# A change to a kernel

A Trainium2 kernel in Tile for eight cores. Each change is traced through the code before it is run; then its result is given, and at the end why.

## The inputs

From the reference program:

~~~python
D_MODEL = 1024
BATCH = 1
SEQ = 2048
DEPTH = 1
GRID_W = 64
CTX_LEN = 256
N_HEADS = 16
N_KV_HEADS = 4
HEAD_DIM = D_MODEL // N_HEADS
Q_GROUP = N_HEADS // N_KV_HEADS
WINDOW = 128
BLOCK = 128
ROPE_THETA = 10000.0
N_POOL_GROUPS = 4
POOL_WINDOWS = (2, 4, 8, 16)
POOL_WIDTH = D_MODEL // 2
POOL_GROUP_DIM = POOL_WIDTH // N_POOL_GROUPS
Q_WIDTH = N_HEADS * HEAD_DIM
KV_WIDTH = N_KV_HEADS * HEAD_DIM
N_BRANCHES = 2
GATE_WIDTH = N_BRANCHES * D_MODEL
IN_WIDTH = Q_WIDTH + 2 * KV_WIDTH + POOL_WIDTH + GATE_WIDTH
D_FF = 4 * D_MODEL
N_MOD = 6
ALPHA = (2.0 * DEPTH) ** 0.25
BETA = (8.0 * DEPTH) ** -0.25
LN_EPS = 1e-6
NEG_INF = -1e30
kernel_name = "hybrid_pool_swa_dit_block"
_first_inputs = setup_float32
_narrow_inputs = setup_float32
~~~

The reference program's inputs, by name, type and shape, before any split over the cores:

~~~text
x: bfloat16 [1, 2048, 1024]
c: bfloat16 [1, 1024]
ctx: bfloat16 [1, 256, 1024]
c_ctx: bfloat16 [1024]
w_ada: bfloat16 [1, 1024, 6144]
b_ada: bfloat16 [1, 6144]
w_in: bfloat16 [1, 1024, 4096]
w_attn_branch: bfloat16 [1, 1024, 1024]
w_pool: bfloat16 [1, 4, 128, 256]
pool_scale: bfloat16 [1, 1024]
attn_sink: bfloat16 [1, 16]
w_out: bfloat16 [1, 1024, 1024]
ln1_g: bfloat16 [1, 1024]
ln1_b: bfloat16 [1, 1024]
w_mlp_in: bfloat16 [1, 1024, 4096]
w_mlp_out: bfloat16 [1, 4096, 1024]
ln2_g: bfloat16 [1, 1024]
ln2_b: bfloat16 [1, 1024]
~~~

## The kernel

This version passes the check below.

~~~python
import math
import ml_dtypes
import numpy as np
import concourse.bass as bass
from concourse import mybir
from concourse.libnrt import PhysicalAddress, get_dma_mask_from_physical, logical_to_physical_core_id
F32 = mybir.dt.float32
BF = mybir.dt.bfloat16
ACT = mybir.ActivationFunctionType
OP = mybir.AluOpType
ET = mybir.EngineType
D = 1024
ALPHA = 2.0 ** 0.25
EPS = 1e-6
NC = 8
ROWS = 256
GROUPS = [list(range(NC))]
def input_shard_spec():
    return {}
def _tables():
    bf = ml_dtypes.bfloat16
    d = np.arange(128) % 64
    half, dd = d // 32, d % 32
    inv = 1.0 / (10000.0 ** ((dd % 16) / 16.0))
    sign = np.where(dd < 16, -1.0, 1.0)
    cs = np.zeros((NC, 128, 2, ROWS), np.float64)
    for p in range(NC):
        pos = np.arange(ROWS) + p * ROWS
        coord = np.where(half[:, None] == 0, (pos // 64)[None], (pos % 64)[None])
        ang = coord * inv[:, None]
        cs[p, :, 0] = np.cos(ang)
        cs[p, :, 1] = np.sin(ang) * sign[:, None]
    sq = np.zeros((128, 2, 128))
    sq[:, 0] = np.eye(128)
    partner = np.where(dd < 16, np.arange(128) + 16, np.arange(128) - 16)
    sq[partner, 1, np.arange(128)] = 1.0
    j, i = np.arange(128)[:, None], np.arange(128)[None]
    mk = np.zeros((NC, 128, 2, 2, 128))
    mk[:, :, :, 0] = (j >= i)[None, :, None]
    mk[:, :, :, 1] = (j <= i)[None, :, None]
    mk[0, :, 0, 0] = 0.0
    mk[NC - 1, :, 1, 1] = 0.0
    ic = np.zeros((NC, 4, ROWS))
    t = np.arange(2048)
    for g, w in enumerate((2, 4, 8, 16)):
        cnt = np.clip(t + w // 2, 0, 2048) - np.clip(t - w // 2, 0, 2048)
        ic[:, g] = (1.0 / cnt).reshape(NC, ROWS)
    fl = np.ones((NC, 2))
    fl[0, 0] = 0.0
    fl[NC - 1, 1] = 0.0
    one = np.zeros((NC, 2, 128))
    one[4:, 0] = 1.0
    one[4:6, 1] = 1.0
    return dict(
        cs=cs.astype(bf), sq=sq.astype(bf), mk=mk.astype(bf), ic=ic.astype(bf),
        fl=fl.astype(np.float32), one=one.astype(bf),
    )
def kernel(tc, ins, outs):
    nc = tc.nc
    out = outs[0]
    T = {k: nc.inline_tensor(v, name="tbl_" + k) for k, v in _tables().items()}
    pid = nc.sync.partition_id()
    x, ctx = ins["x"], ins["ctx"]
    xt = x[0].rearrange("(n p) d -> n p d", p=128)
    w_ada, w_in = ins["w_ada"][0], ins["w_in"][0]
    w_ab, w_pool, w_out = ins["w_attn_branch"][0], ins["w_pool"][0], ins["w_out"][0]
    w1, w2 = ins["w_mlp_in"][0], ins["w_mlp_out"][0]
    from contextlib import ExitStack
    es = ExitStack()
    with es:
        const = es.enter_context(tc.sbuf_pool(name="const", bufs=1))
        ring = es.enter_context(tc.sbuf_pool(name="ring", bufs=10))
        small = es.enter_context(tc.sbuf_pool(name="small", bufs=4))
        mid = es.enter_context(tc.sbuf_pool(name="mid", bufs=1))
        psum = es.enter_context(tc.psum_pool(name="psum", bufs=4))
        psz = es.enter_context(tc.psum_pool(name="psz", bufs=1))
        def acc(name="acc"):
            return psum.tile([128, 512], F32, name=name, tag="acc")
        cT = const.tile([128, 8, 2], BF, name="cT")
        nc.scalar.dma_start(out=cT[:, :, 0], in_=ins["c"][0].rearrange("(p j) -> p j", j=8))
        nc.scalar.dma_start(out=cT[:, :, 1], in_=ins["c_ctx"].rearrange("(p j) -> p j", j=8))
        wa_v = w_ada.rearrange("(p j) n -> p j n", j=8)
        x_own = const.tile([128, 2, D], BF, name="x_own")
        nc.sync.dma_start(out=x_own[:], in_=x[0, bass.ds(pid * ROWS, ROWS), :].rearrange("(n p) d -> p n d", p=128))
        wa1 = ring.tile([128, 8, 512], BF, name="wa1", tag="ring")
        nc.sync.dma_start(out=wa1[:, :, 0:256], in_=wa_v[:, :, bass.ds(pid * 256, 256)])
        b_ada = ins["b_ada"]
        bada1 = const.tile([1, 256], BF, name="bada1")
        nc.sync.dma_start(out=bada1[:], in_=b_ada[0:1, bass.ds(pid * 256, 256)])
        one = const.tile([1, 2, 128], BF, name="one")
        nc.sync.dma_start(out=one[:], in_=T["one"][bass.ds(pid, 1)])
        sq = const.tile([128, 2, 128], BF, name="sq")
        nc.scalar.dma_start(out=sq[:], in_=T["sq"][:])
        ident = sq[:, 0, :]
        att_cm = tc.sbuf_pool(name="att", bufs=1)
        att = att_cm.__enter__()
        early_cm = tc.sbuf_pool(name="early", bufs=1)
        early = early_cm.__enter__()
        jk = early.tile([128, D], BF, name="jk")
        cx = early.tile([32, D], BF, name="cx")
        w_kv = ring.tile([128, 8, 512], BF, name="w_kv", tag="ring")
        nc.sync.dma_start(out=w_kv[:], in_=w_in.rearrange("(k p) n -> p k n", p=128)[:, :, 1024:1536])
        first = tc.manual_schedule(engines={ET.PE, ET.DVE, ET.Activation})
        first.__enter__()
        wz = const.tile([128, 256], BF, name="wz")
        nc.vector.memset(wz[:], 0.0)
        ones = const.tile([128, 2], BF, name="ones")
        nc.vector.memset(ones[:], 1.0)
        mhalf = const.tile([128, 1], F32, name="mhalf")
        nc.vector.memset(mhalf[:], -0.5)
        def warm(n):
            for _ in range(n):
                w_ = acc("warm")
                nc.tensor.matmul(w_[:, 0:256], wz[:, 0:128], wz[:], start=True, stop=True)
        th = small.tile([128, 16], F32, name="th", bufs=1)
        nc.scalar.activation(th[:], cT[:].rearrange("p j c -> p (j c)"), ACT.Tanh, scale=0.5)
        sc = const.tile([128, 8, 2], BF, name="sc")
        thx = small.tile([128, 16], F32, name="thx", bufs=1)
        nc.vector.scalar_tensor_tensor(thx[:], th[:], 1.0, cT[:].rearrange("p j c -> p (j c)"), OP.add, OP.mult)
        nc.vector.tensor_scalar(sc[:].rearrange("p j c -> p (j c)"), thx[:], 0.5, None, OP.mult)
        m1 = const.tile([128, 2, 2], F32, name="m1")
        g1all = const.tile([128, 8, 4], F32, name="g1all")
        def mod_cols(ps, w, n, ncol, bias, flag):
            for c in range(n):
                o_ = ps[:, c * ncol:c * ncol + ncol]
                cc_ = slice(c * 128, c * 128 + 128)
                nc.tensor.matmul(o_, bias[0:1, cc_], ones[0:1, 0:ncol], start=True, stop=False)
                nc.tensor.matmul(o_, flag, ones[0:1, 0:ncol], start=False, stop=False)
                for j in range(8):
                    nc.tensor.matmul(o_, w[:, j, cc_], sc[:, j, 0:ncol], start=False, stop=(j == 7))
        def mod1_send():
            pm = acc("pm1")
            mod_cols(pm, wa1, 2, 2, bada1, one[0:1, 0, :])
            add = nc.vector.tensor_copy(m1[:].rearrange("p a b -> p (a b)"), pm[:, 0:4])
            with tc.collective(replica_groups=GROUPS, shared_outs=[g1all[:]], sems=1) as cc:
                inc = cc.remote_dma_broadcast_einops(g1all[:], m1[:].rearrange("p a b -> p (a b)"), remote_sem=cc.sems[0], repeat="R p f -> S p R f")
                cc.wait_inc(cc.sems[0], inc, acquire=[g1all[:]])
            return add
        def ln_stats(src, eps=EPS, on_act=False, n=128):
            mv = small.tile([128, 2], F32, name="mv")[0:n]
            ve = small.tile([128, 1], F32, name="ve")[0:n]
            if on_act:
                sm = small.tile([128, 2], F32, name="sm", bufs=1)
                m_2 = small.tile([128, 1], F32, name="m_2", bufs=1)
                nc.scalar.activation(jk[:], src, ACT.Copy, accum_out=sm[:, 0:1])
                nc.scalar.activation(jk[:], src, ACT.Square, scale=1.0 / 32.0, accum_out=sm[:, 1:2])
                nc.vector.tensor_scalar(mv[:, 0:1], sm[:, 0:1], 1.0 / D, None, OP.mult)
                nc.vector.tensor_tensor(m_2[:], mv[:, 0:1], mv[:, 0:1], OP.mult)
                nc.vector.scalar_tensor_tensor(ve, sm[:, 1:2], eps, m_2[:], OP.add, OP.subtract)
            else:
                st = small.tile([128, 2, 6], F32, name="st")[0:n]
                for h in range(2):
                    nc.vector.bn_stats(st[:, h, :], src[:, h * 512:h * 512 + 512])
                nc.vector.bn_aggr(mv, st.rearrange("p a b -> p (a b)"))
                nc.vector.tensor_scalar(ve, mv[:, 1:2], eps, None, OP.add)
            rs = small.tile([128, 1], F32, name="rs")[0:n]
            nc.gpsimd.tensor_tensor(rs, ve, mhalf[0:n], OP.pow)
            return mv, rs
        uO = [early.tile([128, ROWS], BF, name=f"uO{k}") for k in range(8)]
        def normalize(src, st):
            xn = early.tile([128, D], BF, name="xn", bufs=2)
            nc.vector.tensor_scalar(xn[:], src, st[0][:, 0:1], st[1], OP.subtract, OP.mult)
            return xn
        def transposes(xns):
            tps = [psum.tile([128, 4, ROWS], BF, name="tp", tag="acc") for _ in range(2)]
            for i, xn in enumerate(xns):
                for k in range(8):
                    nc.tensor.transpose(tps[k % 2][:, k // 2, i * 128:i * 128 + 128], xn[:, k * 128:k * 128 + 128], ident)
            return tps
        def modulate(tps, dst):
            for k in range(8):
                cl = slice(k % 2 * 2, k % 2 * 2 + 1)
                s_, b_ = g1all[:, 4 + k // 2, cl], g1all[:, k // 2, cl]
                if k % 2:
                    nc.scalar.activation(dst[k][:], tps[1][:, k // 2, :], ACT.Identity, bias=b_, scale=s_)
                else:
                    nc.vector.tensor_scalar(dst[k][:], tps[0][:, k // 2, :], s_, b_, OP.mult, OP.add)
        warm(32)
        st0 = ln_stats(x_own[:, 0, :])
        st1 = ln_stats(x_own[:, 1, :], on_act=True)
        xn_o = [normalize(x_own[:, 0, :], st0)]
        m1_add = mod1_send()
        xn_o.append(normalize(x_own[:, 1, :], st1))
        first_load, hold = [], [m1_add]
        def load(dst, src):
            d = nc.sync.dma_start(out=dst, in_=src)
            if not first_load:
                tc.add_manual_dep(d.ins, hold[-1].ins.name, mybir.DependencyInfo(mybir.DependencyClass.Sync, mybir.DependencyReason.DATA), reason="after the exchange's source")
                first_load.append(d)
            else:
                tc.add_manual_dep(d.ins, first_load[0].ins.name, mybir.DependencyInfo(mybir.DependencyClass.NoSync, mybir.DependencyReason.DATA), reason="queue order")
            return d
        def load_ring(src, name):
            t = ring.tile([128, 8, 512], BF, name=name, tag="ring")
            load(t[:], src)
            return t
        def win(cols):
            return w_in.rearrange("(k p) n -> p k n", p=128)[:, :, cols]
        def load_g(i):
            return load_ring(win(slice(2048 + i * 512, 2560 + i * 512)), f"w_g{i}")
        def regroup(i, raw_q):
            t_ = ring.tile([128, 8, 512], BF, name=f"w_q{i}", tag="ring")
            for k in range(8):
                nc.vector.tensor_copy(t_[:, k, :].rearrange("p (j hh d) -> p hh j d", j=4, hh=2), raw_q[:, k, :].rearrange("p (hh j d) -> p hh j d", hh=2, j=4))
            return t_
        load(cx[:], ctx[0, bass.ds(pid * 32, 32), :])
        w_p = load_ring(win(slice(1536, 2048)), "w_p")
        cs = const.tile([128, 2, ROWS], BF, name="cs")
        load(cs[:], T["cs"][bass.ds(pid, 1)])
        wa2 = load_ring(wa_v[:, :, bass.ds(pid * 512 + 2048, 512)], "wa2")
        bada2 = const.tile([1, 512], BF, name="bada2")
        load(bada2[:], b_ada[0:1, bass.ds(pid * 512 + 2048, 512)])
        w_g = [load_g(0), load_g(1)]
        tp_o = transposes(xn_o)
        warm(3)
        modulate(tp_o, uO)
        slab = [att.tile([128, 552], BF, name=f"slab{i}") for i in range(4)]
        sk = [s_[:, 0:256].rearrange("p (c t) -> p c t", c=2) for s_ in slab]
        sv = [s_[:, 256:520].rearrange("p (h e) -> p h e", h=4) for s_ in slab]
        sp_ = [s_[:, 520:552].rearrange("p (g t) -> p g t", g=4) for s_ in slab]
        vc = att.tile([128, 2, 4, 66], BF, name="vc")
        nc.vector.memset(vc[:, :, :, 64:66], 1.0)
        for i in (1, 2):
            nc.vector.memset(sv[i][:, :, 64:66], 1.0)
        qT = [att.tile([128, 2, 4, 128], BF, name=f"qT{i}") for i in range(2)]
        tg = [mid.tile([128, 4, ROWS], BF, name=f"tg{i}") for i in range(4)]
        NE = 272
        pe = att.tile([128, 4, NE], BF, name="pe")
        kvc = att.tile([128, 4, 32], BF, name="kvc")
        kvall = att.tile([128, 8, 4, 32], BF, name="kvall")
        uC = early.tile([128, 4, 2, 32], BF, name="uC")
        m2 = const.tile([128, 4], F32, name="m2")
        g2all = const.tile([128, 8, 4], F32, name="g2all")
        def proj2(lhs, rhs, name):
            ps = acc(name)
            for c in range(2):
                for k in range(8):
                    nc.tensor.matmul(ps[:, c * 256:c * 256 + 256], lhs(c, k), rhs(k), start=(k == 0), stop=(k == 7))
            return ps
        def v_proj(i):
            ps = acc("pv")
            for k in range(8):
                nc.tensor.matmul(ps[:, 0:256], uO[k][:, i * 128 - 128:i * 128], w_kv[:, k, 256:512], start=(k == 0), stop=(k == 7))
            nc.scalar.activation(sv[i][:, :, 0:64], ps[:, 0:256].rearrange("p (h d) -> p h d", h=4), ACT.Copy)
        def p_proj(g):
            ps = acc("pp")
            for k in range(8):
                nc.tensor.matmul(ps[:, 0:256], w_p[:, k, g * 128:g * 128 + 128], uO[k][:], start=(k == 0), stop=(k == 7))
            nc.scalar.activation(pe[:, g, 8:264], ps[:, 0:256], ACT.Copy)
        def rope_raw(ps):
            raw = att.tile([128, 512], BF, name="raw", bufs=3)
            nc.scalar.activation(raw[:], ps[:], ACT.Copy)
            return raw
        def rope_perm(raw):
            pp = acc("prm")
            nc.tensor.matmul(pp[:], sq[:, 1, :], raw[:], start=True, stop=True)
            return pp
        def rope_mix(raw, pp, cos, sin, split):
            t2 = att.tile([128, 512], BF, name="t2", bufs=2)
            nc.vector.tensor_tensor(split(raw[:]), split(raw[:]), cos, OP.mult)
            nc.vector.tensor_tensor(split(t2[:]), split(pp[:]), sin, OP.mult)
            return t2
        def gate_pair(i, halves=(0, 1), open_=[]):
            if halves[0] == 0:
                open_.append(acc("pg"))
            ps = open_[-1]
            for c2 in halves:
                c = i * 2 + c2
                for k in range(8):
                    nc.tensor.matmul(ps[:, c2 * 256:c2 * 256 + 256], w_g[c // 4][:, k, (c % 4) * 128:(c % 4) * 128 + 128], uO[k][:], start=(k == 0), stop=(k == 7))
            if halves[-1] == 1:
                nc.scalar.activation(tg[i // 2][:, i % 2 * 2:i % 2 * 2 + 2, :].rearrange("p c t -> p (c t)"), ps[:], ACT.Tanh, scale=0.5)
        pks = [acc("pk") for _ in range(2)]
        for k in range(8):
            for c in range(2):
                nc.tensor.matmul(pks[c][:, 0:256], w_kv[:, k, c * 128:c * 128 + 128], uO[k][:], start=(k == 0), stop=(k == 7))
        raw_ko = att.tile([128, 512], BF, name="raw", bufs=3)
        for c in range(2):
            nc.scalar.activation(raw_ko[:, c * 256:c * 256 + 256], pks[c][:, 0:256], ACT.Copy)
        st_c = ln_stats(cx[:], n=32)
        xn_c = early.tile([32, D], BF, name="xn_c")
        nc.vector.tensor_scalar(xn_c[:], cx[:], st_c[0][:, 0:1], st_c[1], OP.subtract, OP.mult)
        for i in (1, 2):
            v_proj(i)
        tp_c = psum.tile([128, 4, 2, 32], BF, name="tp_c", tag="acc")
        for k in range(8):
            nc.tensor.transpose(tp_c[:, k // 2, k % 2, :], xn_c[:, k * 128:k * 128 + 128], sq[0:32, 0, 0:32])
        pp_ko = rope_perm(raw_ko)
        g1c = g1all[:].rearrange("p r (j c) -> p c r j", c=2)
        tcx = early.tile([128, 4, 2, 32], F32, name="tcx")
        nc.vector.tensor_tensor(tcx[:], tp_c[:], g1c[:, 1, 4:8].unsqueeze(3).to_broadcast([128, 4, 2, 32]), OP.mult)
        nc.vector.tensor_tensor(uC[:], tcx[:], g1c[:, 1, 0:4].unsqueeze(3).to_broadcast([128, 4, 2, 32]), OP.add)
        for g in range(4):
            p_proj(g)
            if g == 1:
                pc_ = acc("pkc")
                for ch in range(4):
                    for k in range(8):
                        nc.tensor.matmul(pc_[:, ch * 32:ch * 32 + 32], w_kv[:, k, ch * 128:ch * 128 + 128], uC[:, k // 2, k % 2, :], start=(k == 0), stop=(k == 7))
                nc.scalar.activation(kvc[:].rearrange("p a b -> p (a b)"), pc_[:, 0:128], ACT.Copy)
        bc = lambda a: a.unsqueeze(1).to_broadcast([128, 2, 256])
        two = lambda v: v.rearrange("p (c t) -> p c t", c=2)
        t2 = rope_mix(raw_ko, pp_ko, bc(cs[:, 0]), bc(cs[:, 1]), two)
        for i in (1, 2):
            ts_ = slice(i * 128 - 128, i * 128)
            nc.vector.tensor_tensor(sk[i], two(raw_ko[:])[:, :, ts_], two(t2[:])[:, :, ts_], OP.add)
        nc.vector.tensor_copy(sp_[1], pe[:, :, 8:16])
        slab_done = nc.vector.tensor_copy(sp_[2], pe[:, :, 256:264])
        del first_load[0]
        hold.append(slab_done)
        w_qr = [load_ring(win(slice(i * 512, i * 512 + 512)), f"w_qr{i}") for i in range(2)]
        mk = const.tile([128, 2, 2, 128], BF, name="mk")
        load(mk[:], T["mk"][bass.ds(pid, 1)])
        sink = const.tile([128, 16], F32, name="sink")
        sinkb = const.tile([128, 16], BF, name="sinkb")
        load(sinkb[:], ins["attn_sink"][0:1, :].to_broadcast([128, 16]))
        pm2 = acc("pm2")
        mod_cols(pm2, wa2, 4, 1, bada2, one[0:1, 1, :])
        nc.vector.tensor_copy(m2[:], pm2[:, 0:4])
        with tc.collective(replica_groups=GROUPS, shared_outs=[kvall[:], g2all[:], slab[0][:], slab[3][:]], sems=3) as cc:
            flat = "p a b -> p (a b)"
            for arm in tc.SwitchCoreId([ET.Pool]):
                r = arm.logical % NC
                phys = [logical_to_physical_core_id(arm.logical - r + i, arm.node_id_4) for i in range(NC)]
                mask = 0xFFFF
                for p in phys:
                    mask &= get_dma_mask_from_physical(p, phys[0])
                for dst, src, to in ((slab[3], slab[1], (r + NC - 1) % NC), (slab[0], slab[2], (r + 1) % NC)):
                    a_ = PhysicalAddress.from_phys(phys[to])
                    cc.remote_dma(dst[:], src[:], remote_sem=cc.sems[2], pid=a_.pnc, routing_id=arm.pa.rid, dma_engine_mask=mask)
                cc.wait_inc(cc.sems[2], 2 * mask.bit_count(), acquire=[slab[0][:], slab[3][:]])
            inc0 = cc.remote_dma_broadcast_einops(kvall[:].rearrange("p r a b -> p r (a b)"), kvc[:].rearrange(flat), remote_sem=cc.sems[0], repeat="R p f -> S p R f")
            inc1 = cc.remote_dma_broadcast_einops(g2all[:], m2[:], remote_sem=cc.sems[1], repeat="R p f -> S p R f")
            cc.wait_inc(cc.sems[0], inc0, acquire=[kvall[:]])
            cc.wait_inc(cc.sems[1], inc1, acquire=[g2all[:]])
        csq = cs[:].unsqueeze(2).to_broadcast([128, 2, 2, 256])
        def q_proj(kp, jj):
            ps = proj2(lambda c, k: w_q[kp][:, k, (jj * 2 + c) * 128:(jj * 2 + c) * 128 + 128], lambda k: uO[k][:], "pq")
            return rope_raw(ps)
        def q_fin(kp, jj, raw, pp):
            jt = lambda v: v.rearrange("p (j t) -> p j t", j=2)
            t2 = rope_mix(raw, pp, csq[:, 0], csq[:, 1], jt)
            s4 = lambda v: v.rearrange("p (j t q) -> p t j q", j=2, t=2)
            nc.vector.tensor_tensor(qT[kp][:, :, jj * 2:jj * 2 + 2, :], s4(raw[:]), s4(t2[:]), OP.add)
        w_q = [regroup(i, w_qr[i]) for i in range(2)]
        for i in range(4):
            gate_pair(i)
        nc.vector.tensor_scalar(sink[:], sinkb[:], 80.0, None, OP.min)
        nc.scalar.activation(sink[:], sink[:], ACT.Exp)
        raw0 = q_proj(0, 0)
        raw1 = q_proj(0, 1)
        q_fin(0, 0, raw0, rope_perm(raw0))
        raw0 = q_proj(1, 0)
        q_fin(0, 1, raw1, rope_perm(raw1))
        raw1 = q_proj(1, 1)
        q_fin(1, 0, raw0, rope_perm(raw0))
        kvt = att.tile([128, 4, 8, 32], BF, name="kvt")
        nc.scalar.activation(kvt[:].rearrange("p c r t -> p r c t"), kvall[:], ACT.Copy)
        kc = kvt[:].rearrange("p c r t -> p c (r t)")
        vcp = psum.tile([128, 2, 2, 128], BF, name="vcp", tag="acc")
        for i in range(2):
            for v in range(2):
                nc.tensor.transpose(vcp[:, i, v, :], kc[:, 2 + v, i * 128:i * 128 + 128], ident)
        nc.scalar.activation(vc[:, :, :, 0:64], vcp[:].rearrange("p i v (b d) -> p i (v b) d", b=2), ACT.Copy)
        first.__exit__(None, None, None)
        second = tc.manual_schedule(engines={ET.PE})
        second.__enter__()
        fl = const.tile([128, 2], F32, name="fl")
        load(fl[:], T["fl"][bass.ds(pid, 1)].to_broadcast([128, 2]))
        ic = const.tile([128, 4, ROWS], BF, name="ic")
        load(ic[:].rearrange("p g t -> p (g t)"), T["ic"][bass.ds(pid, 1)].rearrange("o g t -> o (g t)").to_broadcast([128, 4 * ROWS]))
        w_g.append(load_g(2))
        w_g.append(load_g(3))
        w_pl = const.tile([128, 4, 256], BF, name="w_pl")
        load(w_pl[:], w_pool.rearrange("g c d -> c g d"))
        ps_col = const.tile([128, 8], BF, name="ps_col")
        load(ps_col[:], ins["pool_scale"][0].rearrange("(k p) -> p k", p=128))
        w_abt = [load_ring(w_ab.rearrange("(k p) n -> p k n", p=128)[:, :, i * 512:i * 512 + 512], f"w_ab{i}") for i in range(2)]
        w_ot = [load_ring(w_out.rearrange("(k p) n -> p k n", p=128)[:, :, i * 512:i * 512 + 512], f"w_o{i}") for i in range(2)]
        lnb = {}
        for nm in ("ln1_g", "ln1_b", "ln2_g", "ln2_b"):
            lnb[nm] = const.tile([128, D], BF, name=nm)
            load(lnb[nm][:], ins[nm][0:1, :].to_broadcast([128, D]))
        attnT = [[mid.tile([128, 4, 128], BF, name=f"attnT{t}{h}") for h in range(2)] for t in range(2)]
        ao = [mid.tile([128, 16, 64], BF, name=f"ao{t}") for t in range(2)]
        den = att.tile([128, 2, 16], F32, name="den")
        rec = att.tile([128, 2, 16], F32, name="rec")
        s2 = att.tile([128, 4, NE], BF, name="s2")
        s4 = att.tile([128, 3, NE], BF, name="s4")
        pooled = mid.tile([128, 4, ROWS], BF, name="pooled")
        psf = const.tile([128, 8], F32, name="psf")
        g2bf = const.tile([128, 8, 4], BF, name="g2bf")
        gb = const.tile([128, 2, D], BF, name="gb")
        def pooling():
            nc.vector.tensor_scalar(pe[:, :, 0:8], sp_[0], fl[:, 0:1], None, OP.mult)
            nc.vector.tensor_scalar(pe[:, :, 264:272], sp_[3], fl[:, 1:2], None, OP.mult)
            nc.vector.tensor_tensor(s2[:, :, 0:271], pe[:, :, 0:271], pe[:, :, 1:272], OP.add)
            nc.vector.tensor_tensor(pooled[:, 0, :], s2[:, 0, 7:263], ic[:, 0, :], OP.mult)
            nc.vector.tensor_tensor(s4[:, :, 0:269], s2[:, 1:4, 0:269], s2[:, 1:4, 2:271], OP.add)
            nc.vector.tensor_tensor(pooled[:, 1, :], s4[:, 0, 6:262], ic[:, 1, :], OP.mult)
            nc.vector.tensor_tensor(s2[:, 2:4, 0:265], s4[:, 1:3, 0:265], s4[:, 1:3, 4:269], OP.add)
            nc.vector.tensor_tensor(pooled[:, 2, :], s2[:, 2, 4:260], ic[:, 2, :], OP.mult)
            nc.vector.tensor_tensor(s4[:, 2, 0:257], s2[:, 3, 0:257], s2[:, 3, 8:265], OP.add)
            nc.vector.tensor_tensor(pooled[:, 3, :], s4[:, 2, 0:256], ic[:, 3, :], OP.mult)
            nc.vector.tensor_tensor(pooled[:], pooled[:], pe[:, :, 8:264], OP.subtract)
        def mod2_use():
            nc.vector.tensor_copy(g2bf[:], g2all[:])
            for gi, (r0, f) in enumerate(((0, 0.5 / ALPHA), (6, 1.0 / ALPHA))):
                for h in range(2):
                    pb = acc("pb")
                    for c in range(4):
                        nc.tensor.matmul(pb[:, c * 128:c * 128 + 128], g2bf[:, r0 + h, c:c + 1].to_broadcast([128, 128]), ident, start=True, stop=True)
                    nc.scalar.activation(gb[:, gi, h * 512:h * 512 + 512], pb[:], ACT.Copy, scale=f)
            for i in range(2):
                for k in range(8):
                    nc.vector.tensor_tensor(w_ot[i][:, k, :], w_ot[i][:, k, :], gb[:, 0, i * 512:i * 512 + 512], OP.mult)
        def pool_gate(c):
            nc.vector.tensor_scalar(tg[2 + c // 4][:, c % 4, :], tg[2 + c // 4][:, c % 4, :], 1.0, psf[:, c:c + 1], OP.add, OP.mult)
        def pool_out(c2):
            pl = acc("ppl")
            for c1 in range(2):
                c = c2 * 2 + c1
                nc.tensor.matmul(pl[:, c1 * 256:c1 * 256 + 256], w_pl[:, c // 2, (c % 2) * 128:(c % 2) * 128 + 128], pooled[:, c // 2, :], start=True, stop=True)
            d_ = tg[2 + c2 // 2][:, c2 % 2 * 2:c2 % 2 * 2 + 2, :].rearrange("p c t -> p (c t)")
            nc.vector.tensor_tensor(d_, pl[:], d_, OP.mult)
        def psf_cast():
            nc.vector.tensor_copy(psf[:], ps_col[:])
        def scores(t, kp, kt):
            sps = psz.tile([128, 2, 512], F32, name="sps", tag="z", bufs=2)
            for b in range(2):
                sl = slice(b * 64, b * 64 + 64)
                if kt < 3:
                    kk = sk[t + kt][sl, kp, :]
                else:
                    kk = kc[sl, kp, (kt - 3) * 128:(kt - 3) * 128 + 128]
                nc.tensor.matmul(sps[:, b, :], kk, qT[kp][sl, t].rearrange("p j q -> p (j q)"), start=True, stop=True)
            pt_ = att.tile([128, 2, 512], BF, name="pt_", bufs=8)
            nc.scalar.activation(pt_[:], sps[:], ACT.Exp, scale=0.125)
            if kt in (0, 2):
                mv_ = pt_[:].rearrange("p b (j q) -> p (b j) q", j=4)
                mb = mk[:, t, kt // 2, :].unsqueeze(1).to_broadcast([128, 8, 128])
                nc.gpsimd.tensor_tensor(mv_, mv_, mb, OP.mult)
            return pt_
        def v_of(t, kt, kv, n):
            return sv[t + kt][:, kv, 0:n] if kt < 3 else vc[:, kt - 3, kv, 0:n]
        def weighted(t, kp, b, pts):
            kv = kp * 2 + b
            pa = acc("pa")
            for j in range(4):
                for n, kt in enumerate(KTS):
                    nc.tensor.matmul(pa[:, j * 65:j * 65 + 65], pts[kt][:, b, j * 128:j * 128 + 128], v_of(t, kt, kv, 65), start=(n == 0), stop=(n == 4))
            pav = pa[:, 0:260].rearrange("p (j e) -> p j e", j=4)
            hs = slice(kv * 4, kv * 4 + 4)
            nc.vector.tensor_tensor(den[:, t, hs], pav[:, :, 64], sink[:, hs], OP.add)
            nc.vector.reciprocal(rec[:, t, hs], den[:, t, hs])
            nc.vector.tensor_tensor(ao[t][:, hs, :], pav[:, :, 0:64], rec[:, t, hs].unsqueeze(2).to_broadcast([128, 4, 64]), OP.mult)
        KTS = (0, 2, 1, 3, 4)
        from functools import partial
        def pool_gates1():
            psf_cast()
            for c in range(6):
                pool_gate(c)
        d2 = att.tile([128, 2, 16], F32, name="d2")
        ok = att.tile([128, 2, 16], F32, name="ok")
        okb = att.tile([128, 2, 16], BF, name="okb")
        n_ok = att.tile([1, 1], mybir.dt.int32, name="n_ok")
        def check_den():
            nc.vector.tensor_tensor(d2[:], den[:], sink[:].unsqueeze(1).to_broadcast([128, 2, 16]), OP.subtract)
            nc.vector.tensor_scalar(ok[:], d2[:], 1e25, None, OP.is_le)
            nc.vector.scalar_tensor_tensor(okb[:], den[:], 1e-25, ok[:], OP.is_ge, OP.mult)
        def count_ok():
            pc = acc("pc")
            nc.tensor.matmul(pc[0:1, 0:32], ones[:, 0:1], okb[:].rearrange("p t h -> p (t h)"), start=True, stop=True)
            with nc.allow_low_precision(reason="a sum of ones, exact in int32"):
                nc.vector.tensor_reduce(n_ok[:], pc[0:1, 0:32], axis=mybir.AxisListType.X, op=OP.add)
        pe_fill = [lambda: q_fin(1, 1, raw1, rope_perm(raw1)), pooling]
        pe_fill += [partial(gate_pair, i, (h,)) for i in (4, 5) for h in (0, 1)]
        pe_fill += [mod2_use] + [partial(gate_pair, 6, (h,)) for h in (0, 1)]
        pe_fill += [pool_gates1] + [partial(pool_out, c) for c in range(3)]
        def next_fill(n=1):
            for _ in range(n):
                if pe_fill:
                    pe_fill.pop(0)()
        prev = None
        for t in range(2):
            for kp in range(2):
                pts = {}
                for n, kt in enumerate((2, 1, 3, 4, 0) if t == kp == 0 else KTS):
                    pts[kt] = scores(t, kp, kt)
                    if n == 1 and prev is not None:
                        weighted(*prev[:2], 0, prev[2])
                    elif n == 2 and prev is not None:
                        weighted(*prev[:2], 1, prev[2])
                    else:
                        next_fill()
                prev = (t, kp, pts)
        weighted(*prev[:2], 0, prev[2])
        weighted(*prev[:2], 1, prev[2])
        check_den()
        next_fill(100)
        gate_pair(7)
        count_ok()
        for c in (6, 7):
            pool_gate(c)
        pool_out(3)
        early_cm.__exit__(None, None, None)
        n_val = nc.values_load(n_ok[0:1, 0:1], min_val=0, max_val=4096)
        with tc.sbuf_pool(name="again", bufs=1) as again, tc.If(n_val < 4096):
            mbias = again.tile([128, 2, 2, 128], F32, name="mbias")
            for t in range(2):
                for i in range(2):
                    pm_ = psum.tile([128, 128], BF, name="pm_", tag="acc")
                    nc.tensor.transpose(pm_[:], mk[:, t, i, :], ident)
                    nc.vector.tensor_scalar(mbias[:, t, i, :], pm_[:], 1.0, 1e30, OP.subtract, OP.mult)
            sraw = again.tile([128, 16], F32, name="sraw")
            nc.vector.tensor_copy(sraw[:], sinkb[:])
            qs = again.tile([128, 2, 2, 128], BF, name="qs")
            with tc.For_i(0, 4, hint_engines=()) as j:
                for kp in range(2):
                    nc.vector.tensor_copy(qs[:, kp], qT[kp][:, :, bass.ds(j, 1), :].rearrange("p t o q -> p t (o q)"))
                for t, kp, b in [(t, kp, b) for t in range(2) for kp in range(2) for b in range(2)]:
                    kv, sl = kp * 2 + b, slice(b * 64, b * 64 + 64)
                    hd = bass.ds(j + kv * 4, 1)
                    sps = psz.tile([128, 2, 512], F32, name="sag", tag="z", bufs=2)
                    q_ = qs[sl, kp, t, :]
                    for n in range(3):
                        nc.tensor.matmul(sps[:, 0, n * 128:n * 128 + 128], q_, sk[t + n][sl, kp, :], start=True, stop=True)
                    nc.tensor.matmul(sps[:, 1, 0:256], q_, kc[sl, kp, :], start=True, stop=True)
                    sa = again.tile([128, 640], F32, name="sa", bufs=2)
                    nc.scalar.activation(sa[:, 0:384], sps[:, 0, 0:384], ACT.Copy, scale=0.125)
                    nc.scalar.activation(sa[:, 384:640], sps[:, 1, 0:256], ACT.Copy, scale=0.125)
                    for i in range(2):
                        nc.vector.tensor_tensor(sa[:, i * 256:i * 256 + 128], sa[:, i * 256:i * 256 + 128], mbias[:, t, i, :], OP.add)
                    mx = again.tile([128, 4], F32, name="mx", bufs=2)
                    nc.vector.tensor_reduce(mx[:, 0:1], sa[:], axis=mybir.AxisListType.X, op=OP.max)
                    nc.vector.tensor_tensor(mx[:, 0:1], mx[:, 0:1], sraw[:, hd], OP.max)
                    nc.vector.tensor_scalar(mx[:, 1:2], mx[:, 0:1], -1.0, None, OP.mult)
                    pr = again.tile([128, 640], BF, name="pr", bufs=2)
                    dn = again.tile([128, 2], F32, name="dn", bufs=2)
                    nc.scalar.activation(pr[:], sa[:], ACT.Exp, bias=mx[:, 1:2], accum_out=dn[:, 0:1])
                    nc.scalar.activation(dn[:, 1:2], sraw[:, hd], ACT.Exp, bias=mx[:, 1:2])
                    nc.vector.tensor_tensor(dn[:, 0:1], dn[:, 0:1], dn[:, 1:2], OP.add)
                    nc.vector.reciprocal(dn[:, 1:2], dn[:, 0:1])
                    tpp = psum.tile([128, 5, 128], BF, name="tpp", tag="acc")
                    for kt in range(5):
                        nc.tensor.transpose(tpp[:, kt, :], pr[:, kt * 128:kt * 128 + 128], ident)
                    prT = again.tile([128, 5, 128], BF, name="prT", bufs=2)
                    nc.vector.tensor_copy(prT[:], tpp[:])
                    po = acc("po")
                    for kt in range(5):
                        nc.tensor.matmul(po[:, 0:64], prT[:, kt, :], v_of(t, kt, kv, 64), start=(kt == 0), stop=(kt == 4))
                    nc.vector.tensor_scalar(ao[t][:, hd, :].rearrange("p o d -> p (o d)"), po[:, 0:64], dn[:, 1:2], None, OP.mult)
        att_cm.__exit__(None, None, None)
        late = es.enter_context(tc.sbuf_pool(name="late", bufs=1, reuse_waits="tile"))
        mT = [[mid.tile([128, 4, 128], BF, name=f"mT{t}{f}") for f in range(2)] for t in range(2)]
        x1 = [late.tile([128, D], BF, name=f"x1_{t}") for t in range(2)]
        u2T = [[late.tile([128, 128], BF, name=f"u2T{t}{k}") for k in range(8)] for t in range(2)]
        tps = {}
        def attn_t(t):
            tps = [psum.tile([128, 4, 128], BF, name="tpa", tag="acc") for _ in range(2)]
            for k in range(8):
                nc.tensor.transpose(tps[k // 4][:, k % 4, :], ao[t][:, 2 * k:2 * k + 2, :].rearrange("p h d -> p (h d)"), ident)
            nc.scalar.activation(attnT[t][0][:], tps[0][:], ACT.Copy)
            nc.vector.tensor_copy(attnT[t][1][:], tps[1][:])
        def merge(t, f):
            tcol = slice(t * 128, t * 128 + 128)
            pa = acc("pad")
            for c4 in range(4):
                for k in range(8):
                    nc.tensor.matmul(pa[:, c4 * 128:c4 * 128 + 128], w_abt[f][:, k, c4 * 128:c4 * 128 + 128], attnT[t][k // 4][:, k % 4, :], start=(k == 0), stop=(k == 7))
            ma = mid.tile([128, 4, 128], BF, name="ma", bufs=2)
            nc.vector.scalar_tensor_tensor(ma[:], tg[f][:, :, tcol], 1.0, pa[:].rearrange("p (c t) -> p c t", c=4), OP.add, OP.mult)
            nc.vector.tensor_tensor(mT[t][f][:], ma[:], tg[2 + f][:, :, tcol], OP.add)
        def out_start(t, n, ks, zs):
            if ks[0] == 0:
                nc.tensor.matmul(zs[n], ident, x_own[:, t, n * 512:n * 512 + 512], start=True, stop=False)
            for k in ks:
                nc.tensor.matmul(zs[n], mT[t][k // 4][:, k % 4, :], w_ot[n][:, k, :], start=False, stop=(k == 7))
        def ln_stats2(srcs, eps):
            st = small.tile([128, 2, 6], F32, name="st2")
            for h in range(2):
                nc.vector.bn_stats(st[:, h, :], srcs[h])
            mv = small.tile([128, 2], F32, name="mv2")
            nc.vector.bn_aggr(mv[:], st[:].rearrange("p a b -> p (a b)"))
            ve = small.tile([128, 1], F32, name="ve2")
            rs = small.tile([128, 1], F32, name="rs2")
            nc.vector.tensor_scalar(ve[:], mv[:, 1:2], eps, None, OP.add)
            nc.gpsimd.tensor_tensor(rs[:], ve[:], mhalf[:], OP.pow)
            nm_ = small.tile([128, 1], F32, name="nmr2")
            nc.vector.scalar_tensor_tensor(nm_[:], mv[:, 0:1], -1.0, rs[:], OP.mult, OP.mult)
            return mv, rs, nm_
        def out_norm(t, zs):
            mv, rs, nm_ = ln_stats2(zs, EPS / ALPHA ** 2)
            xn1 = late.tile([128, D], BF, name="xn1", bufs=2)
            nc.scalar.activation(xn1[:, 0:512], zs[0], ACT.Identity, bias=nm_[:], scale=rs[:])
            nc.vector.tensor_scalar(xn1[:, 512:1024], zs[1], mv[:, 0:1], rs[:], OP.subtract, OP.mult)
            nc.vector.tensor_tensor(xn1[:], xn1[:], lnb["ln1_g"][:], OP.mult)
            nc.vector.tensor_tensor(x1[t][:], xn1[:], lnb["ln1_b"][:], OP.add)
            mv, rs = ln_stats(x1[t][:])
            xn2 = late.tile([128, D], BF, name="xn2", bufs=2)
            nc.vector.tensor_scalar(xn2[:], x1[t][:], mv[:, 0:1], rs, OP.subtract, OP.mult)
            return xn2
        def acc_bf(name):
            return psum.tile([128, 8, 128], BF, name=name, tag="acc")
        def to_u2(t, xn2):
            tps = [psum.tile([128, 4, 128], BF, name="tp2", tag="acc") for _ in range(2)]
            for k in range(8):
                nc.tensor.transpose(tps[k % 2][:, k // 2, :], xn2[:, k * 128:k * 128 + 128], ident)
            for k in range(8):
                if k % 2:
                    nc.scalar.activation(u2T[t][k][:], tps[1][:, k // 2, :], ACT.Identity, bias=g2all[:, 2 + k // 4, k % 4:k % 4 + 1], scale=g2all[:, 4 + k // 4, k % 4:k % 4 + 1])
                else:
                    nc.vector.tensor_scalar(u2T[t][k][:], tps[0][:, k // 2, :], g2all[:, 4 + k // 4, k % 4:k % 4 + 1], g2all[:, 2 + k // 4, k % 4:k % 4 + 1], OP.mult, OP.add)
        attn_t(0)
        merge(0, 0)
        merge(0, 1)
        attn_t(1)
        z0 = [psz.tile([128, 2, 512], F32, name="z1", tag="z", bufs=2)[:, 0, :] for n in range(2)]
        for n in range(2):
            out_start(0, n, range(8), z0)
        xn2_0 = out_norm(0, z0)
        merge(1, 0)
        merge(1, 1)
        w1t = [load_ring(w1.rearrange("(k p) n -> p k n", p=128)[:, :, i * 512:i * 512 + 512], f"w1_{i}") for i in range(8)]
        hTs = [late.tile([128, 32, 128], BF, name=f"hT{t}", tag=f"hT{t}") for t in range(2)]
        w2v = w2.rearrange("(s k p) n -> s p k n", s=8, p=128)
        w2t = []
        for i in range(8):
            t_ = ring.tile([128, 4, 1024], BF, name=f"w2_{i}", tag="ring")
            load(t_[:], w2v[i])
            w2t.append(t_)
        def scale_w2(i):
            for k in range(4):
                nc.vector.tensor_tensor(w2t[i][:, k, :], w2t[i][:, k, :], gb[:, 1, :], OP.mult)
        def mlp_in(i, t):
            tcol = slice(t * 128, t * 128 + 128)
            ph = acc("ph")
            for c4 in range(4):
                for k in range(8):
                    nc.tensor.matmul(ph[:, c4 * 128:c4 * 128 + 128], w1t[i][:, k, c4 * 128:c4 * 128 + 128], u2T[t][k][:], start=(k == 0), stop=(k == 7))
            rl = late.tile([128, 512], BF, name="rl", bufs=3)
            nc.scalar.activation(rl[:], ph[:], ACT.Relu)
            v = rl[:].rearrange("p (c t) -> p c t", c=4)
            nc.vector.tensor_tensor(hTs[t][:, i * 4:i * 4 + 4, :], v, v, OP.mult)
        z1 = [acc("z1")[:] for n in range(2)]
        for n in range(2):
            out_start(1, n, range(4), z1)
        out_start(1, 0, range(4, 8), z1)
        to_u2(0, xn2_0)
        out_start(1, 1, range(4, 8), z1)
        xn2_1 = out_norm(1, z1)
        for i in range(3):
            mlp_in(i, 0)
        to_u2(1, xn2_1)
        mlp_in(3, 0)
        for i in range(4):
            mlp_in(i, 1)
        for i in range(4, 8):
            mlp_in(i, 0)
            mlp_in(i, 1)
        for i in range(8):
            scale_w2(i)
        def to_rank0(pieces, stores):
            with tc.collective(replica_groups=GROUPS, shared_outs=[ga for ga, _ in pieces], sems=len(pieces), alternate_barrier_sems=True) as cc:
                for arm in tc.SwitchCoreId([ET.Pool, ET.SP]):
                    r = arm.logical % NC
                    base = arm.logical - r
                    phys = [logical_to_physical_core_id(base + i, arm.node_id_4) for i in range(NC)]
                    masks = [get_dma_mask_from_physical(p, phys[0]) for p in phys]
                    dst = PhysicalAddress.from_phys(phys[0])
                    for i, (ga, og) in enumerate(pieces):
                        cc.remote_dma(ga[:, r, :], og[:], remote_sem=cc.sems[i], pid=dst.pnc, routing_id=arm.pa.rid, dma_engine_mask=masks[r])
                    if r == 0:
                        for i, ((ga, _), dst_) in enumerate(zip(pieces, stores)):
                            cc.wait_inc(cc.sems[i], sum(m.bit_count() for m in masks), acquire=[ga])
                            nc.sync.dma_start(out=dst_, in_=ga)
        ov = out[0].rearrange("(r t p) d -> t p r d", r=8, t=2)
        quarter = [slice(i * 256, i * 256 + 256) for i in range(4)]
        for t in range(2):
            zt = [acc("z2") for n in range(3)]
            cols = (slice(0, 512), quarter[2], quarter[3])
            zq = [zt[0][:, 0:256], zt[0][:, 256:512], zt[1][:, 0:256], zt[2][:, 0:256]]
            st = small.tile([128, 4, 6], F32, name="st4")
            for n in range(3):
                z_ = zt[n][:, 0:512 if n == 0 else 256]
                nc.tensor.matmul(z_, ident, x1[t][:, cols[n]], start=True, stop=False)
                for kf in range(32):
                    nc.tensor.matmul(z_, hTs[t][:, kf, :], w2t[kf // 4][:, kf % 4, cols[n]], start=False, stop=(kf == 31))
                for q in ((0, 1), (2,), (3,))[n]:
                    nc.vector.bn_stats(st[:, q, :], zq[q])
            mv = small.tile([128, 2], F32, name="mv2")
            nc.vector.bn_aggr(mv[:], st[:].rearrange("p a b -> p (a b)"))
            ve = small.tile([128, 1], F32, name="ve2")
            rs = small.tile([128, 1], F32, name="rs2")
            nc.vector.tensor_scalar(ve[:], mv[:, 1:2], EPS / ALPHA ** 2, None, OP.add)
            nc.gpsimd.tensor_tensor(rs[:], ve[:], mhalf[:], OP.pow)
            onf = late.tile([128, 512], F32, name="onf", bufs=1)
            nc.vector.scalar_tensor_tensor(onf[:], zt[0][:], mv[:, 0:1], lnb["ln2_g"][:, 0:512], OP.subtract, OP.mult)
            nm_ = small.tile([128, 1], F32, name="nmr2")
            nc.vector.scalar_tensor_tensor(nm_[:], mv[:, 0:1], -1.0, rs[:], OP.mult, OP.mult)
            pieces = []
            for q in range(4):
                og = late.tile([128, 256], BF, name=f"og{q}", bufs=1)
                if q < 2:
                    nc.vector.scalar_tensor_tensor(og[:], onf[:, quarter[q]], rs[:], lnb["ln2_b"][:, quarter[q]], OP.mult, OP.add)
                else:
                    on = late.tile([128, 256], BF, name="on", bufs=2)
                    nc.scalar.activation(on[:], zq[q], ACT.Identity, bias=nm_[:], scale=rs[:])
                    nc.vector.tensor_tensor(on[:], on[:], lnb["ln2_g"][:, quarter[q]], OP.mult)
                    nc.vector.tensor_tensor(og[:], on[:], lnb["ln2_b"][:, quarter[q]], OP.add)
                if t == 0 and q % 2 == 0:
                    gah = ring.tile([128, 8, 512], BF, name=f"ga{t}{q}", tag="ring")
                ga = gah[:, :, q % 2 * 256:q % 2 * 256 + 256] if t == 0 else ring.tile([128, 8, 256], BF, name=f"ga{t}{q}", tag="ring")[:]
                pieces.append((ga, og))
            to_rank0(pieces, [ov[t, :, :, quarter[q]] for q in range(4)])
        second.__exit__(None, None, None)
~~~

## The check

Each version is built for the chip and then run in the instruction-level simulator with its race detector on. The run must end, and the outputs must be finite and agree with the reference within bounds. A version can fail by a data race, a semaphore race, a deadlock, NaN or inf, wrong values, a read of memory that it has not written, or a refusal by the build. The simulator fills memory that was never written with NaN and refuses most reads of bytes that still belong to an earlier tile. Tile gives a tile its slot at its first write; tiles of one tag take their slots in the order in which the code first writes them, while other ready work may be reordered; a deadlock over slots is found when the kernel is built.

## Change 1, to the kernel above

~~~diff
--- before.py
+++ after.py
@@ -354,17 +354,18 @@
         q_fin(0, 1, raw1, rope_perm(raw1))
         raw1 = q_proj(1, 1)
         q_fin(1, 0, raw0, rope_perm(raw0))
-        kvt = att.tile([128, 4, 8, 32], BF, name="kvt")
-        nc.scalar.activation(kvt[:].rearrange("p c r t -> p r c t"), kvall[:], ACT.Copy)
-        kc = kvt[:].rearrange("p c r t -> p c (r t)")
-        vcp = psum.tile([128, 2, 2, 128], BF, name="vcp", tag="acc")
-        for i in range(2):
-            for v in range(2):
-                nc.tensor.transpose(vcp[:, i, v, :], kc[:, 2 + v, i * 128:i * 128 + 128], ident)
-        nc.scalar.activation(vc[:, :, :, 0:64], vcp[:].rearrange("p i v (b d) -> p i (v b) d", b=2), ACT.Copy)
         first.__exit__(None, None, None)
         second = tc.manual_schedule(engines={ET.PE})
         second.__enter__()
+        kvt = att.tile([128, 4, 8, 32], BF, name="kvt")
+        nc.vector.tensor_copy(kvt[:].rearrange("p c r t -> p r c t"), kvall[:])
+        kc = kvt[:].rearrange("p c r t -> p c (r t)")
+        def vc_rows():
+            vcp = psum.tile([128, 2, 2, 128], BF, name="vcp", tag="acc")
+            for i in range(2):
+                for v in range(2):
+                    nc.tensor.transpose(vcp[:, i, v, :], kc[:, 2 + v, i * 128:i * 128 + 128], ident)
+            nc.vector.tensor_copy(vc[:, :, :, 0:64], vcp[:].rearrange("p i v (b d) -> p i (v b) d", b=2))
         fl = const.tile([128, 2], F32, name="fl")
         load(fl[:], T["fl"][bass.ds(pid, 1)].to_broadcast([128, 2]))
         ic = const.tile([128, 4, ROWS], BF, name="ic")
@@ -410,7 +411,7 @@
                     pb = acc("pb")
                     for c in range(4):
                         nc.tensor.matmul(pb[:, c * 128:c * 128 + 128], g2bf[:, r0 + h, c:c + 1].to_broadcast([128, 128]), ident, start=True, stop=True)
-                    nc.scalar.activation(gb[:, gi, h * 512:h * 512 + 512], pb[:], ACT.Copy, scale=f)
+                    nc.vector.tensor_scalar(gb[:, gi, h * 512:h * 512 + 512], pb[:], f, None, OP.mult)
             for i in range(2):
                 for k in range(8):
                     nc.vector.tensor_tensor(w_ot[i][:, k, :], w_ot[i][:, k, :], gb[:, 0, i * 512:i * 512 + 512], OP.mult)
@@ -439,7 +440,8 @@
             if kt in (0, 2):
                 mv_ = pt_[:].rearrange("p b (j q) -> p (b j) q", j=4)
                 mb = mk[:, t, kt // 2, :].unsqueeze(1).to_broadcast([128, 8, 128])
-                nc.gpsimd.tensor_tensor(mv_, mv_, mb, OP.mult)
+                eng = nc.vector if t == kp == 1 and kt == 2 else nc.gpsimd
+                eng.tensor_tensor(mv_, mv_, mb, OP.mult)
             return pt_
         def v_of(t, kt, kv, n):
             return sv[t + kt][:, kv, 0:n] if kt < 3 else vc[:, kt - 3, kv, 0:n]
@@ -452,31 +454,28 @@
             pav = pa[:, 0:260].rearrange("p (j e) -> p j e", j=4)
             hs = slice(kv * 4, kv * 4 + 4)
             nc.vector.tensor_tensor(den[:, t, hs], pav[:, :, 64], sink[:, hs], OP.add)
+            nc.vector.tensor_scalar(ok[:, t, hs], pav[:, :, 64], 1e25, None, OP.is_le)
+            nc.vector.scalar_tensor_tensor(okb[:, t, hs], den[:, t, hs], 1e-25, ok[:, t, hs], OP.is_ge, OP.mult)
             nc.vector.reciprocal(rec[:, t, hs], den[:, t, hs])
             nc.vector.tensor_tensor(ao[t][:, hs, :], pav[:, :, 0:64], rec[:, t, hs].unsqueeze(2).to_broadcast([128, 4, 64]), OP.mult)
         KTS = (0, 2, 1, 3, 4)
         from functools import partial
         def pool_gates1():
             psf_cast()
-            for c in range(6):
+            for c in range(4):
                 pool_gate(c)
-        d2 = att.tile([128, 2, 16], F32, name="d2")
         ok = att.tile([128, 2, 16], F32, name="ok")
         okb = att.tile([128, 2, 16], BF, name="okb")
         n_ok = att.tile([1, 1], mybir.dt.int32, name="n_ok")
-        def check_den():
-            nc.vector.tensor_tensor(d2[:], den[:], sink[:].unsqueeze(1).to_broadcast([128, 2, 16]), OP.subtract)
-            nc.vector.tensor_scalar(ok[:], d2[:], 1e25, None, OP.is_le)
-            nc.vector.scalar_tensor_tensor(okb[:], den[:], 1e-25, ok[:], OP.is_ge, OP.mult)
         def count_ok():
             pc = acc("pc")
             nc.tensor.matmul(pc[0:1, 0:32], ones[:, 0:1], okb[:].rearrange("p t h -> p (t h)"), start=True, stop=True)
             with nc.allow_low_precision(reason="a sum of ones, exact in int32"):
                 nc.vector.tensor_reduce(n_ok[:], pc[0:1, 0:32], axis=mybir.AxisListType.X, op=OP.add)
-        pe_fill = [lambda: q_fin(1, 1, raw1, rope_perm(raw1)), pooling]
+        pe_fill = [lambda: q_fin(1, 1, raw1, rope_perm(raw1)), pooling, vc_rows]
         pe_fill += [partial(gate_pair, i, (h,)) for i in (4, 5) for h in (0, 1)]
-        pe_fill += [mod2_use] + [partial(gate_pair, 6, (h,)) for h in (0, 1)]
-        pe_fill += [pool_gates1] + [partial(pool_out, c) for c in range(3)]
+        pe_fill += [mod2_use] + []
+        pe_fill += [pool_gates1] + [partial(pool_out, c) for c in range(2)]
         def next_fill(n=1):
             for _ in range(n):
                 if pe_fill:
@@ -485,7 +484,7 @@
         for t in range(2):
             for kp in range(2):
                 pts = {}
-                for n, kt in enumerate((2, 1, 3, 4, 0) if t == kp == 0 else KTS):
+                for n, kt in enumerate(KTS):
                     pts[kt] = scores(t, kp, kt)
                     if n == 1 and prev is not None:
                         weighted(*prev[:2], 0, prev[2])
@@ -496,12 +495,14 @@
                 prev = (t, kp, pts)
         weighted(*prev[:2], 0, prev[2])
         weighted(*prev[:2], 1, prev[2])
-        check_den()
         next_fill(100)
+        gate_pair(6, (0,))
+        count_ok()
+        gate_pair(6, (1,))
         gate_pair(7)
-        count_ok()
-        for c in (6, 7):
+        for c in range(4, 8):
             pool_gate(c)
+        pool_out(2)
         pool_out(3)
         early_cm.__exit__(None, None, None)
         n_val = nc.values_load(n_ok[0:1, 0:1], min_val=0, max_val=4096)
@@ -612,9 +613,9 @@
                 else:
                     nc.vector.tensor_scalar(u2T[t][k][:], tps[0][:, k // 2, :], g2all[:, 4 + k // 4, k % 4:k % 4 + 1], g2all[:, 2 + k // 4, k % 4:k % 4 + 1], OP.mult, OP.add)
         attn_t(0)
+        attn_t(1)
         merge(0, 0)
         merge(0, 1)
-        attn_t(1)
         z0 = [psz.tile([128, 2, 512], F32, name="z1", tag="z", bufs=2)[:, 0, :] for n in range(2)]
         for n in range(2):
             out_start(0, n, range(8), z0)
@@ -649,10 +650,9 @@
         to_u2(0, xn2_0)
         out_start(1, 1, range(4, 8), z1)
         xn2_1 = out_norm(1, z1)
-        for i in range(3):
+        for i in range(4):
             mlp_in(i, 0)
         to_u2(1, xn2_1)
-        mlp_in(3, 0)
         for i in range(4):
             mlp_in(i, 1)
         for i in range(4, 8):
~~~

### Trace

1. Hunks in order.
 (a) `kvt`, `kc`, `vcp`, `vc` move from inside `first` to after `second.__enter__()`. Both copies become `nc.vector.tensor_copy`, and the transposes go into `vc_rows` (tags `acc`, att pool).
 (b) `gb` is scaled by `nc.vector.tensor_scalar` instead of ScalarE.
 (c) One mask multiply, at t=kp=1 and kt=2, goes to VectorE.
 (d) `ok` and `okb` are computed in `weighted`; `d2` and `check_den` are gone; `pool_gates1` covers c 0..3.
 (e) `pe_fill` gains `vc_rows` and loses the gate-6 halves and `pool_out(2)`.
 (f) The first score group uses `KTS`.
 (g) The tail reorders gate 6, `count_ok`, gate 7, the pool gates and outs.
 (h) `attn_t(1)` moves ahead of `merge(0, 0)`.
 (i) `mlp_in(3, 0)` moves ahead of `to_u2(1, xn2_1)`.

2. Fill list by hand. It holds q_fin(1,1), pooling, vc_rows, 4a, 4b, 5a, 5b, mod2_use, pool_gates1, pool_out 0, pool_out 1: 11 entries.
 Group (0,0), `prev` None: five fills, namely q_fin, pooling, vc_rows, 4a, 4b.
 Group (0,1): n=0 gives 5a, n=1 and n=2 give `weighted` of (0,0), n=3 gives 5b, n=4 gives mod2_use.
 Group (1,0): n=0 pool_gates1, two `weighted`, then pool_out 0 and 1.
 Group (1,1): the list is empty, so only the two `weighted` run. `next_fill(100)` then does nothing.

3. Does anything read `vc` or `kc` before it is written? `scores` at kt=3 reads `kc`, a view of `kvt`, whose copy is traced before the loop. `vc` is read by `v_of` in `weighted`, first at (0,1) n=1, and `vc_rows` is traced at (0,0) n=2. Columns 64:66 still come from the memset in `first`. The copy fills 0:64, so the read of 0:65 is covered.

4. Is q_fin(1,1) early enough? It writes `qT[1][:, :, 2:4, :]`. The first read is `scores(0, 1, 0)`, after the first fill. The (0,0) group reads `qT[0]`, finished by q_fin(0,0) and q_fin(0,1) in `first`. Closed.

5. Are the new VectorE operands legal? `kvt` viewed as p r c t has three free dims (8, 4, 32), matching `kvall`, both in SBUF.
 `vcp` is bf16 in PSUM; the Trainium skill's PSUM page lets VectorE read any dtype at element alignment, and the output is SBUF. The rearranged source has i step 256, (v b) step 64 with count 4, d 64, against a destination of [128,2,4,64]: shapes agree.
 `tensor_scalar(gb, pb, f)` has one PSUM input and an immediate.
 `ok[:, t, hs]` takes `pav[:, :, 64]`, one PSUM input of [128,4]. `okb` then takes two SBUF tensors starting at partition 0, hence one quadrant. The VectorE mask has two SBUF inputs at partition 0, shape [128,8,128] each. Nothing here is refused.

6. Does scoring kt=0 first create a cycle? `sk[0]` lies in `slab[0]`, delivered by the neighbour's `remote_dma` and acquired by `cc.wait_inc(cc.sems[2], ...)` on Pool. The send's sources are `slab[1]`, `slab[2]`, `kvc` and `m2`, all produced in `first`, before this PE instruction on every core. PE merely stalls. The Pool mask multiplies come after that wait and need only `sps` and `mk`, so no edge leads back to the exchange.

7. Could an `acc` tile stay open across too many others? There are four slots. Pair 4 opens at (0,0) n=3 and closes at n=4 with none between. Pair 5 opens at (0,1) n=0; two `pa` tiles intervene; it closes at n=3. Three slots at most. `mod2_use` then takes four `pb`, each drained by one VectorE operation. Pair 6 has one `pc` between its halves. `gate_pair(6, (1,))` takes `open_[-1]`, the tile opened by (6, (0,)), since nobody else appended. Other engines' reads of those tiles depend on data already issued, so slots come back.

8. `pt_` has bufs=8. Group (0,0) uses 1–5; (0,1) takes 6, 7, 8 by n=2; both `weighted` calls precede the ninth at n=3, which reuses tile 1 after its last reader in PE order. In the changed first group five slots suffice whatever the kt order. `pts[kt]` is keyed by kt, and `weighted` walks all of `KTS`, so values stay matched.

9. Pool gates: `pool_gate(c)` touches `tg[2 + c//4][:, c % 4]`. c 0..3 lie in `tg[2]`, written by pairs 4 and 5, both closed before pool_gates1. `psf_cast` precedes them. `pool_out(0)` and `pool_out(1)` write `tg[2]` 0:2 and 2:4. c 4..7 lie in `tg[3]`, filled by pairs 6 and 7, then gated, then `pool_out(2)`, `pool_out(3)`. Each gate is applied once and each out once: four outs, eight gates. `uO` lives in `early`; gate 6 and 7 are traced before `early_cm.__exit__`.

10. Is the count still 4096 on healthy data? Old: den − sink ≤ 1e25; new: the raw sum ≤ 1e25, the same quantity without rounding. The other test on `den` is kept. `weighted` runs for t 0..1 and kv 0..3, writing hs in fours: all 32 columns of `okb`. The last two calls precede `count_ok`, so 128 × 32 = 4096. `ok` and `okb` are closure names assigned before the first call of `weighted`, so the names resolve. `n_ok` is written before `values_load`.

11. Ring tags: order of first writes is unchanged: wa1, w_kv, w_p, wa2, w_g0, w_g1, w_qr0, w_qr1, w_q0, w_q1, then w_g2 onward. `mod2_use` now sits at (0,1) n=4 and needs w_o0 and w_o1. These need slots freed among the first ones, whose readers (mod_cols, projections, gate pairs 0..3) are all in `first`. Gate 6 comes later, but `w_g3` is held to gate 7 in both versions, and the w1 loads that might want its slot are consumed only in `mlp_in`, behind gate 7 on PE. No cycle.

12. `attn_t(1)` early: four `tpa` tiles, each emptied by a ScalarE or VectorE copy that depends on `ao` alone; `merge(0,0)` then takes `pad`. `ao[1]` is finished before the If. `mlp_in(3, 0)` reads w1t[3] and u2T[0], both independent of `to_u2(1)`; `z1` slots are released by `out_norm(1, z1)`, which needs no `ph`. After four `mlp_in`, `to_u2(1)` takes two slots that Relu frees.

13. Does any ordering vanish with the removed ScalarE work? The dropped copies carried data dependences on `kvall`, `vcp` and `pb`; the first two also had their place in `first`'s manual order on ScalarE, which adds no waits. Their VectorE replacements access the same tiles, which Tile tracks, and VectorE is not in `second`'s manual set, so it can be placed after its inputs. In-place mask writes on `pt_` follow the exp and precede `weighted`'s matmuls, by the same tile tracking.

14. Weighing: no fault emerges. The riskiest new access is `v_of` reading `vc` in the first `weighted`, closed by `vc_rows` being third in `pe_fill`, two fills ahead of 5a. The remaining doubt is a slot cycle from VectorE reordering, for which no edge was found. The forecast is a pass.

Verdict before the run: it passes the check (chance of passing: 88 in 100).

### Result

The version passed the check.

## Why change 1 passed

A near version read memory that it had not written, or went out of bounds:

~~~text
concourse.bass_interp.WorkerFailure: Worker process crashed during simulation: 1 (exit code 1), 2 (exit code 1), 3 (exit code 1), 4 (exit code 1), 5 (exit code 1), 6 (exit code 1), 7 (exit code 1), 8 (exit code 1)
Worker 1 raised RuntimeError: Attempt to read data for sbuf tensor tg3_334 (id: 58) accessed memory that's uninitialized
(The other workers' errors are in this exception's `raised`, and on stderr.)
~~~

From that version to this one:

~~~diff
--- before.py
+++ after.py
@@ -463,5 +463,5 @@
         def pool_gates1():
             psf_cast()
-            for c in range(6):
+            for c in range(4):
                 pool_gate(c)
         ok = att.tile([128, 2, 16], F32, name="ok")
@@ -476,5 +476,5 @@
         pe_fill += [partial(gate_pair, i, (h,)) for i in (4, 5) for h in (0, 1)]
         pe_fill += [mod2_use] + []
-        pe_fill += [pool_gates1] + [partial(pool_out, c) for c in range(3)]
+        pe_fill += [pool_gates1] + [partial(pool_out, c) for c in range(2)]
         def next_fill(n=1):
             for _ in range(n):
@@ -501,6 +501,7 @@
         gate_pair(6, (1,))
         gate_pair(7)
-        for c in (6, 7):
+        for c in range(4, 8):
             pool_gate(c)
+        pool_out(2)
         pool_out(3)
         early_cm.__exit__(None, None, None)
~~~

The tile at stake is `tg[3]`. Change 1 moves gate pair 6 from the fill list to the tail. Only `gate_pair(6)` and `gate_pair(7)` first write that tile: `tg[i // 2]` is `tg[3]` for both. `pool_gate(c)` reads and rewrites `tg[2 + c // 4][:, c % 4, :]`, so c = 4 and 5 touch `tg[3]`, and `pool_out(2)` multiplies into `tg[3][:, 0:2, :]`.

In this version `pool_gates1` stops at `range(4)`, `pool_out` in the list stops at `range(2)`, and `range(4, 8)`, `pool_out(2)` and `pool_out(3)` stand after both halves of pair 6 and after `gate_pair(7)`. Every read of `tg[3]` follows its write.

The near version kept `range(6)` and `range(3)`. Its `pool_gates1` ran at group (1,0), n = 0, before pair 6 in the tail. The message names `tg3_334` and "uninitialized", which fits `pool_gate(4)`, its first reader in the code's order. The old kernel kept `range(6)` safely because both halves of pair 6 stood before `pool_gates1` in `pe_fill`.

The check fails a VectorE read of an SBUF tile that was never written: such a read needs an earlier write in the code's order, since Tile's dependences follow that order.

The trace in hindsight. The forecast was right. Step 9 decided it: c 0..3 lie in `tg[2]`, c 4..7 in `tg[3]`, and pairs 6 and 7 come before their gates and outs.

Step 6 is false in "The Pool mask multiplies come after that wait": `cc.wait_inc` executes nothing on Pool by default. Later accesses of the acquired buffers, such as PE's read of `slab[0]`, wait for the count.

Step 14 is false in "two fills ahead of 5a": `vc_rows` is third and 5a sixth, three places ahead, with two fills between. It also ranks `vc` as riskiest, while the near version broke on `tg[3]`.

Step 12 is false in "`ao[1]` is finished before the If": when the branch is taken, its body rewrites `ao[t][:, hd, :]` for both values of `t`. The conclusion stands, because `attn_t(1)` is traced after the If.

The pass settles the slot-cycle doubt of step 14, since a deadlock over slots is found when the kernel is built; nothing was run on a chip.

To carry over. When a producer is moved later out of a list of deferred calls, map each remaining call's index to the tile it reads, as `2 + c // 4` here, and check that every one still follows the write.
